# Software-pipelining the HGRN chunk loop of phase_mix: gate computation moved one trip ahead, projection matmuls interleaved with score levels

A Trainium2 kernel in raw Bass, reviewed for correctness before it was run.

## The reference

~~~python
import jax, jax.numpy as jnp
from jax import lax
import numpy as np
D_MODEL = 1024
BATCH = 1
SEQ = 1024
DEPTH = 1
N_META = 16
CHUNK = 128
HGRN_HEADS = 4
HGRN_HEAD_DIM = 128
HGRN_WIDTH = HGRN_HEADS * HGRN_HEAD_DIM
CONV_GROUPS = 4
CONV_WIDTH_CH = 512
CONV_K = 3
MIX_WIDTH = HGRN_WIDTH + CONV_WIDTH_CH
IN_PROJ_WIDTH = 4 * HGRN_WIDTH + 3 * CONV_WIDTH_CH
N_EXPERTS = 64
TOP_K = 8
EXPERT_FF = 256
SHARED_FF = 256
ROUTED_SCALE = 2.5
EXPERT_BLOCK = 128
EPS = 1e-6
kernel_name = 'hymba_hgrn2_shortconv_moe'
def rmsnorm(x, g):
    xf = x.astype(jnp.float32)
    y = xf * lax.rsqrt(jnp.mean(xf * xf, axis=-1, keepdims=True) + EPS)
    return (y * g.astype(jnp.float32)).astype(x.dtype)
def group_rmsnorm(x, g, n_groups):
    shp = x.shape
    xf = x.astype(jnp.float32).reshape(shp[:-1] + (n_groups, shp[-1] // n_groups))
    y = xf * lax.rsqrt(jnp.mean(xf * xf, axis=-1, keepdims=True) + EPS)
    return (y.reshape(shp) * g.astype(jnp.float32)).astype(x.dtype)
def hgrn2_mixer(q, f_pre, i_val, g_out, lb, norm_g):
    bsz, t_len, _ = q.shape
    lb = lb.astype(jnp.float32)
    z = f_pre.astype(jnp.float32)
    log_f = jnp.log(lb + (1.0 - lb) * jax.nn.sigmoid(z))
    k = (1.0 - lb) * jax.nn.sigmoid(-z)
    pad = CHUNK - N_META
    def to_chunks(a):
        a = jnp.pad(a.astype(jnp.float32), ((0, 0), (pad, 0), (0, 0)))
        n = a.shape[1] // CHUNK
        return a.reshape(bsz, n, CHUNK, HGRN_HEADS, HGRN_HEAD_DIM).transpose(1, 0, 3, 2, 4)
    qc, kc, vc, lfc = to_chunks(q), to_chunks(k), to_chunks(i_val), to_chunks(log_f)
    causal = jnp.tril(jnp.ones((CHUNK, CHUNK), dtype=bool))
    def step(state, inp):
        qb, kb, vb, lfb = inp
        b = jnp.cumsum(lfb, axis=2)
        diff = b[:, :, :, None, :] - b[:, :, None, :, :]
        decay = jnp.exp(jnp.where(causal[:, :, None], diff, -jnp.inf))
        scores = jnp.einsum('bhtd,bhsd,bhtsd->bhts', qb, kb, decay)
        o = (jnp.einsum('bhts,bhsv->bhtv', scores, vb)
             + jnp.einsum('bhtd,bhdv->bhtv', qb * jnp.exp(b), state))
        b_last = b[:, :, -1:, :]
        state = (jnp.exp(b_last[:, :, 0, :])[..., None] * state
                 + jnp.einsum('bhsd,bhsv->bhdv', kb * jnp.exp(b_last - b), vb))
        return state, o
    s0 = jnp.zeros((bsz, HGRN_HEADS, HGRN_HEAD_DIM, HGRN_HEAD_DIM), jnp.float32)
    _, o = lax.scan(step, s0, (qc, kc, vc, lfc))
    n = o.shape[0]
    o = o.transpose(1, 0, 3, 2, 4).reshape(bsz, n * CHUNK, HGRN_WIDTH)[:, pad:]
    o = group_rmsnorm(o, norm_g, HGRN_HEADS) * jax.nn.silu(g_out.astype(jnp.float32))
    return o.astype(q.dtype)
def short_conv_mixer(b_gate, c_gate, v, conv_w, norm_g):
    u = c_gate * v
    y = lax.conv_general_dilated(
        u, conv_w[:, None, :].astype(u.dtype), window_strides=(1,),
        padding=[(CONV_K - 1, 0)], dimension_numbers=('NWC', 'WIO', 'NWC'),
        feature_group_count=CONV_WIDTH_CH)
    return group_rmsnorm(b_gate * y, norm_g, CONV_GROUPS)
def swiglu(x, w_gate, w_up, w_down):
    return (jax.nn.silu(x @ w_gate) * (x @ w_up)) @ w_down
def moe_ffn(xn, w_router, router_bias, w_gate_e, w_up_e, w_down_e, w_gate_s, w_up_s, w_down_s):
    bsz, t_len, d = xn.shape
    xt = xn.reshape(-1, d)
    n_tok = xt.shape[0]
    scores = jax.nn.sigmoid((xt @ w_router).astype(jnp.float32))
    _, top_idx = lax.top_k(scores + router_bias.astype(jnp.float32), TOP_K)
    top_s = jnp.take_along_axis(scores, top_idx, axis=-1)
    gates = top_s / jnp.sum(top_s, axis=-1, keepdims=True) * ROUTED_SCALE
    m = n_tok * TOP_K
    flat_e = top_idx.reshape(-1)
    flat_tok = jnp.repeat(jnp.arange(n_tok, dtype=jnp.int32), TOP_K)
    flat_g = gates.reshape(-1)
    order = jnp.argsort(flat_e, stable=True)
    e_sorted, tok_sorted, g_sorted = flat_e[order], flat_tok[order], flat_g[order]
    counts = jnp.bincount(flat_e, length=N_EXPERTS)
    starts = jnp.cumsum(counts) - counts
    padded = (counts + EXPERT_BLOCK - 1) // EXPERT_BLOCK * EXPERT_BLOCK
    pad_ends = jnp.cumsum(padded)
    pad_starts = pad_ends - padded
    dest = pad_starts[e_sorted] + jnp.arange(m, dtype=jnp.int32) - starts[e_sorted]
    n_blocks = -(-m // EXPERT_BLOCK) + N_EXPERTS
    rows = n_blocks * EXPERT_BLOCK
    src_tok = jnp.zeros((rows,), jnp.int32).at[dest].set(tok_sorted)
    row_gate = jnp.zeros((rows,), jnp.float32).at[dest].set(g_sorted)
    block_expert = jnp.minimum(
        jnp.searchsorted(pad_ends, jnp.arange(n_blocks) * EXPERT_BLOCK, side='right'),
        N_EXPERTS - 1)
    def expert_block(args):
        tok_idx, g, e = args
        xb = xt[tok_idx]
        yb = swiglu(xb, w_gate_e[e], w_up_e[e], w_down_e[e])
        return yb * g[:, None].astype(yb.dtype)
    y_rows = lax.map(expert_block, (src_tok.reshape(n_blocks, EXPERT_BLOCK),
                                    row_gate.reshape(n_blocks, EXPERT_BLOCK),
                                    block_expert))
    routed = jnp.zeros_like(xt).at[src_tok].add(y_rows.reshape(rows, d))
    shared = swiglu(xt, w_gate_s, w_up_s, w_down_s)
    return (routed + shared).reshape(bsz, t_len, d)
def setup_inputs(seed: int = 0) -> dict:
    key = jax.random.key(seed)
    ks = jax.random.split(key, 20)
    nrm = jax.random.normal
    return {
        'x': nrm(ks[0], (BATCH, SEQ, D_MODEL), jnp.float32),
        'meta_tokens': nrm(ks[1], (N_META, D_MODEL), jnp.float32),
        'norm_mix_g': 1.0 + 0.02 * nrm(ks[2], (DEPTH, D_MODEL), jnp.float32),
        'w_in': nrm(ks[3], (DEPTH, D_MODEL, IN_PROJ_WIDTH), jnp.float32) * D_MODEL ** -0.5,
        'lb_table': 0.5 * nrm(ks[4], (DEPTH + 1, HGRN_WIDTH), jnp.float32),
        'hgrn_norm_g': 1.0 + 0.02 * nrm(ks[5], (DEPTH, HGRN_WIDTH), jnp.float32),
        'conv_w': nrm(ks[6], (DEPTH, CONV_K, CONV_WIDTH_CH), jnp.float32) * CONV_K ** -0.5,
        'conv_norm_g': 1.0 + 0.02 * nrm(ks[7], (DEPTH, CONV_WIDTH_CH), jnp.float32),
        'w_out': nrm(ks[8], (DEPTH, MIX_WIDTH, D_MODEL), jnp.float32) * MIX_WIDTH ** -0.5,
        'norm_ffn_g': 1.0 + 0.02 * nrm(ks[9], (DEPTH, D_MODEL), jnp.float32),
        'w_router': nrm(ks[10], (DEPTH, D_MODEL, N_EXPERTS), jnp.float32) * D_MODEL ** -0.5,
        'router_bias': 0.01 * nrm(ks[11], (DEPTH, N_EXPERTS), jnp.float32),
        'w_gate_e': nrm(ks[12], (DEPTH, N_EXPERTS, D_MODEL, EXPERT_FF), jnp.float32) * D_MODEL ** -0.5,
        'w_up_e': nrm(ks[13], (DEPTH, N_EXPERTS, D_MODEL, EXPERT_FF), jnp.float32) * D_MODEL ** -0.5,
        'w_down_e': nrm(ks[14], (DEPTH, N_EXPERTS, EXPERT_FF, D_MODEL), jnp.float32) * EXPERT_FF ** -0.5,
        'w_gate_s': nrm(ks[15], (DEPTH, D_MODEL, SHARED_FF), jnp.float32) * D_MODEL ** -0.5,
        'w_up_s': nrm(ks[16], (DEPTH, D_MODEL, SHARED_FF), jnp.float32) * D_MODEL ** -0.5,
        'w_down_s': nrm(ks[17], (DEPTH, SHARED_FF, D_MODEL), jnp.float32) * SHARED_FF ** -0.5,
        'norm_final_g': 1.0 + 0.02 * nrm(ks[18], (D_MODEL,), jnp.float32),
    }
def reference(x, meta_tokens, norm_mix_g, w_in, lb_table, hgrn_norm_g, conv_w, conv_norm_g,
              w_out, norm_ffn_g, w_router, router_bias, w_gate_e, w_up_e, w_down_e,
              w_gate_s, w_up_s, w_down_s, norm_final_g):
    bsz = x.shape[0]
    meta = jnp.broadcast_to(meta_tokens.astype(x.dtype)[None], (bsz, N_META, D_MODEL))
    h = jnp.concatenate([meta, x], axis=1)
    lower_bounds = jnp.cumsum(jax.nn.softmax(lb_table.astype(jnp.float32), axis=0), axis=0)
    split_at = np.cumsum([HGRN_WIDTH] * 4 + [CONV_WIDTH_CH] * 3)[:-1].tolist()
    for l in range(DEPTH):
        xn = rmsnorm(h, norm_mix_g[l])
        proj = xn @ w_in[l]
        q, f_pre, i_val, g_out, b_gate, c_gate, v = jnp.split(proj, split_at, axis=-1)
        y_hgrn = hgrn2_mixer(q, f_pre, i_val, g_out, lower_bounds[l], hgrn_norm_g[l])
        y_conv = short_conv_mixer(b_gate, c_gate, v, conv_w[l], conv_norm_g[l])
        h = h + jnp.concatenate([y_hgrn, y_conv], axis=-1) @ w_out[l]
        h = h + moe_ffn(rmsnorm(h, norm_ffn_g[l]), w_router[l], router_bias[l],
                        w_gate_e[l], w_up_e[l], w_down_e[l],
                        w_gate_s[l], w_up_s[l], w_down_s[l])
    return rmsnorm(h, norm_final_g)[:, N_META:]
_drawn_inputs = setup_inputs
def setup_inputs(seed=0):
    import zlib
    import numpy as np
    out = dict(_drawn_inputs(seed))
    spreads = {}
    factors = {}
    for name, (base, spread) in spreads.items():
        noise = np.random.default_rng([zlib.crc32(name.encode()), seed]).standard_normal(out[name].shape)
        drawn = base * np.exp(spread * noise) if base else spread * noise
        out[name] = __import__('jax').numpy.asarray(drawn.astype(out[name].dtype))
    for name, factor in factors.items():
        out[name] = (out[name] * factor).astype(out[name].dtype)
    return out
~~~

## The kernel before

This version passed the check below.

Parts that the change does not touch are left out, as marked.

~~~python
import concourse.bass as bass
from concourse import mybir
from contextlib import ExitStack
F32 = mybir.dt.float32
F32R = mybir.dt.float32r
I32 = mybir.dt.int32
ALU = mybir.AluOpType
ACT = mybir.ActivationFunctionType
P = 128
D = 1024
KT = D // P
T = 1024
TT = T // P
META = 16
ALL = META + T
HEADS = 4
HW = HEADS * P
E_N = 64
TOPK = 8
FF = 256
EPS = 1e-6
LEVELS = [64, 32, 16, 8, 4, 2, 1]
CAP = 168
CAP1 = CAP - P
ITEMS = E_N + (T * TOPK) // CAP + 3
MORE = -(-T // CAP) - 1
ROUTED_SCALE = 2.5
Z_LOW = -80.0
class Chain:
    def __init__(self, engine, sem):
        self.engine, self.sem, self.base, self.k = engine, sem, 0, 0
    def __call__(self, ins):
        ins.then_inc(self.sem, 1)
        self.k += 1
        self.engine.wait_ge(self.sem, self.base + self.k)
    def enter(self, i, steps):
        self.start = self.base + self.k
        self.steps, self.base, self.k = steps, i * steps + self.start, 0
    def leave(self, turns):
        assert self.k == self.steps, (self.k, self.steps)
        self.base, self.k = self.start + turns * self.steps, 0
def bcast(ap, n):
    return ap.rearrange("p (a o) -> p a o", o=1).to_broadcast([ap.shape[0], ap.shape[1], n])
def setup(nc, ctx, ins, K):
    def sb(name, shape, dt=F32):
        return ctx.enter_context(nc.sbuf_tensor(name, shape, dt))
# ... lines 47 to 53 left out
def phase_norm(nc, ins, K):
    x = ins["x"].rearrange("b (j p) n -> p (b j) n", p=P)
    with ExitStack() as ctx:
        def sb(name, shape, dt=F32):
            return ctx.enter_context(nc.sbuf_tensor(name, shape, dt))
# ... lines 59 to 64 left out
        pt = [ctx.enter_context(nc.psum_tensor(f"pt{i}", [P, 4, P], F32)) for i in range(4)]
        sem = lambda n: ctx.enter_context(nc.semaphore(n))
# ... lines 67 to 148 left out
def phase_mix(nc, ctx_out, ins, K):
    w_in = ins["w_in"].rearrange("l (p t) n -> p (l t) n", t=KT)
    COL_Q, COL_F, COL_I, COL_GB, COL_CV = 0, HW, 2 * HW, 3 * HW, 5 * HW
    def keep(name, shape, dt=F32):
        return ctx_out.enter_context(nc.sbuf_tensor(name, shape, dt))
# ... lines 154 to 157 left out
    with ExitStack() as ctx:
        def sb(name, shape, dt=F32):
            return ctx.enter_context(nc.sbuf_tensor(name, shape, dt))
        def ps(name, shape):
            return ctx.enter_context(nc.psum_tensor(name, shape, F32))
        sem = lambda n: ctx.enter_context(nc.semaphore(n))
        FP = sb("FP", [P, HEADS, ALL])
        VT = sb("VT", [P, TT, HW])
        VM = sb("VM", [META, HW])
# ... lines 167 to 172 left out
        masks = sb("masks", [P, len(LEVELS), HEADS * 64], mybir.dt.int16)
        restart = sb("restart", [P, HEADS, P])
        cw = sb("cw", [P, 3, HEADS])
        tap = sb("tap", [P, 256])
        names = ("Z", "EZ", "SG", "KK", "BB", "QS", "QE", "DK", "KE", "KTS", "VC", "ST", "SCT")
        Z, EZ, SG, KK, BB, QS, QE, DK, KE, KTS, VC, ST, SCT = (sb(n, [P, HEADS, P]) for n in names)
        FV, LF = Z, EZ
        DD, WW = ([spare[:, 2 * D + HW * (2 * k + i):2 * D + HW * (2 * k + i + 1)].rearrange("p (h t) -> p h t", h=HEADS)
                   for i in range(2)] for k in range(2))
        blast = sb("blast", [P, HEADS])
        oml, lb = lbw[:, 3, :], lbw[:, 2, :]
        bank = [ps(f"bank{i}", [P, 512]) for i in range(2)]
        bankm = ps("bankm", [P, 512])
        sc = [ps(f"sc{i}", [P, HEADS * P]) for i in range(2)]
        kt_ps, o_ps, st_ps = ps("kt_ps", [P, HEADS, P]), ps("o_ps", [P, HEADS, P]), ps("st_ps", [P, HEADS, P])
        s_wi, s_lb = sem("wi_in"), sem("lb_in")
        s_w = [sem(f"w_in{i}") for i in range(4)]
        s_wfree = [sem(f"w_free{i}") for i in range(4)]
        s_mm, s_out = sem("projected"), sem("projection_stored")
        s_cst0, s_cst = sem("masks_cleared"), sem("masks_set")
        s_d, s_t = sem("dve_steps"), sem("turns")
# ... lines 194 to 196 left out
        s_cp = sem("chunk_copied")
        s_dd, s_ww0, s_ww, s_s, s_p = sem("decay_logs"), sem("decays"), sem("factors"), sem("scores"), sem("scores_kept")
        s_de, s_ee = sem("end_logs"), sem("end_decays")
        s_ke, s_kt, s_kts = sem("k_end"), sem("k_end_turned"), sem("k_end_stored")
        s_kq = sem("kq_ready")
        s_o, s_oev, s_st, s_stk = sem("o_ready"), sem("o_stored"), sem("state_term"), sem("state_kept")
        block = ctx.enter_context(nc.Block())
        L1, L2 = HEADS, TT
        V_GROUPS = TT + 1
        @block.sync
        def _(sp):
            sp.dma_start(wi[:, :, :], w_in[:, :, COL_I:COL_I + HW]).then_inc(s_wi, 16)
            sp.dma_start(lbt[:, :, :], ins["lb_table"].rearrange("l (h p) -> p l h", p=P),
                         allow_slow_non_contiguous=True).then_inc(s_lb, 16)
            sp.dma_start(cw[:, :, :].rearrange("p k h -> p (k h)"), ins["conv_w"].rearrange("l k (h p) -> p (l k h)", p=P),
                         allow_slow_non_contiguous=True).then_inc(s_vec, 16)
            for k, name in enumerate(("hgrn_norm_g", "conv_norm_g")):
                sp.dma_start(K.ng[:, k, :], ins[name].rearrange("l (h p) -> p (l h)", p=P),
                             allow_slow_non_contiguous=True).then_inc(s_vec, 16)
            with sp.Fori(0, L1) as i:
                for s, col in ((0, COL_F), (1, COL_Q)):
                    sp.wait_ge(s_wfree[s], i + 1)
                    sp.sem_inc(s_t, 1)
                    sp.dma_start(wbuf[s][:, :, :], w_in[:, :, bass.ds(i * P + col, P)]).then_inc(s_w[s], 16)
            with sp.Fori(0, L2) as i:
                for s, col in ((2, COL_CV), (3, COL_GB)):
                    sp.wait_ge(s_wfree[s], i + 1)
                    sp.sem_inc(s_t, 1)
                    sp.dma_start(wbuf[s][:, :, :], w_in[:, :, bass.ds(i * P + col, P)]).then_inc(s_w[s], 16)
        @block.gpsimd
        def _(pool):
            pool.memset(restart[:, :, :], 1.0).then_inc(s_cst0, 1)
            pool.memset(masks[:, :, :], 1).then_inc(s_cst0, 1)
            pool.wait_ge(s_cst0, 2)
            pool.memset(restart[:, :, 0:1], 0.0).then_inc(s_cst, 1)
            for l, half in enumerate(LEVELS):
                n = 64 // half
# ... lines 234 to 241 left out
            for h in range(HEADS):
                stored = V_GROUPS + 5 * L1 + 5 * (HEADS + h)
                C, V = K.CV[:, h, :], K.CV[:, HEADS + h, :]
                y = V[:, META:ALL]
                pool.wait_ge(s_out, stored + 3)
                step(pool.tensor_tensor(C[:, META - 2:ALL], C[:, META - 2:ALL], V[:, META - 2:ALL], ALU.mult))
                step(pool.tensor_scalar(y, C[:, META - 2:ALL - 2], cw[:, 0, h:h + 1], None, ALU.mult))
                for k in (1, 2):
                    for a in range(0, T, 256):
                        u = C[:, META - 2 + k + a:META - 2 + k + a + 256]
                        step(pool.tensor_scalar(tap[:, :], u, cw[:, k, h:h + 1], None, ALU.mult))
                        step(pool.tensor_tensor(y[:, a:a + 256], y[:, a:a + 256], tap[:, :], ALU.add))
                pool.wait_ge(s_out, stored + 5)
                step(pool.tensor_tensor(y, y, K.GB[:, HEADS + h, :], ALU.mult))
        @block.tensor
        def _(pe):
            def group(out, n, lhs, rhs):
                for t in range(KT):
                    last = pe.matmul(out, lhs(t), rhs(t), start=(t == 0), stop=(t == KT - 1))
                last.then_inc(s_mm, 1)
            pe.wait_ge(s_wi, 16)
            for j in range(V_GROUPS):
                if j >= 2:
                    pe.wait_ge(s_out, j - 1)
                n, col = (P, META + j * P) if j < TT else (META, 0)
                group(bank[j % 2][0:n, :], n, lambda t: K.xT[:, t, col:col + n], lambda t: wi[:, t, :])
            def project(s, b, base):
                cols = slice(META + 512 * b, META + 512 * b + 512)
                pe.wait_ge(s_out, base - 1)
                group(bank[b][:, :], 512, lambda t: wbuf[s][:, t, :], lambda t: K.xT[:, t, cols])
            def project_meta(s, base):
                pe.wait_ge(s_out, base - 1)
                group(bankm[:, 0:META], META, lambda t: wbuf[s][:, t, :], lambda t: K.xT[:, t, 0:META])
            pe.wait_ge(s_mm, V_GROUPS)
            for s in range(4):
                pe.sem_inc(s_wfree[s], 1)
            with pe.Fori(0, L1) as i:
                base = i * 5 + V_GROUPS
                pe.wait_ge(s_w[0], i * 16 + 16)
                project_meta(0, base)
                project(0, 0, base + 1)
                project(0, 1, base + 2)
                pe.sem_inc(s_t, 1)
                pe.wait_ge(s_mm, base + 3)
                pe.sem_inc(s_wfree[0], 1)
                pe.wait_ge(s_w[1], i * 16 + 16)
                project(1, 0, base + 3)
                project(1, 1, base + 4)
                pe.wait_ge(s_mm, base + 5)
                pe.sem_inc(s_wfree[1], 1)
            pe.wait_ge(s_ke, 1)
            for h in range(HEADS):
# ... lines 294 to 296 left out
            for h in range(HEADS):
                last = pe.matmul(st_ps[:, h, :], KTS[0:META, h, :], VM[:, h * P:(h + 1) * P], start=True, stop=True)
            last.then_inc(s_st, 1)
            with pe.Fori(0, L2) as i:
                base = i * 5 + V_GROUPS + 5 * L1
                NS = len(LEVELS) + 1
                def level(l):
                    if l == 0:
                        pe.wait_ge(s_kq, i + 1)
                        pe.wait_ge(s_p, i * NS + 1)
                        for h in range(HEADS):
                            last = pe.matmul(sc[0][:, h * P:(h + 1) * P], KK[:, h, :], QS[:, h, :], start=True, stop=True)
                    else:
                        half = LEVELS[l - 1]
                        pe.wait_ge(s_ww, i * len(LEVELS) + l)
                        pe.wait_ge(s_p, i * NS + l)
                        W = WW[l % 2]
                        for h in range(HEADS):
                            late = W[:, h, :].rearrange("p (b z r) -> p b z r", z=2, r=half)[:, :, 1, :]
                            last = pe.matmul(sc[l % 2][:, h * 64:(h + 1) * 64], W[:, h, :], late, start=True, stop=True)
                    last.then_inc(s_s, 1)
                pe.wait_ge(s_w[2], i * 16 + 16)
                project_meta(2, base)
                project(2, 0, base + 1)
                level(0)
                level(1)
                project(2, 1, base + 2)
                pe.wait_ge(s_mm, base + 3)
                pe.sem_inc(s_wfree[2], 1)
                level(2)
                level(3)
                pe.wait_ge(s_w[3], i * 16 + 16)
                project(3, 0, base + 3)
                level(4)
                level(5)
                level(6)
                pe.wait_ge(s_ke, i + 2)
                for h in range(HEADS):
                    last = pe.transpose(kt_ps[:, h, :], KE[:, h, :], K.ident[:, :])
                last.then_inc(s_kt, 1)
                project(3, 1, base + 4)
                pe.wait_ge(s_mm, base + 5)
                pe.sem_inc(s_wfree[3], 1)
                level(7)
                pe.wait_ge(s_kts, i + 2)
                for h in range(HEADS):
                    last = pe.matmul(st_ps[:, h, :], KTS[:, h, :], VC[:, h, :], start=True, stop=True)
                last.then_inc(s_st, 1)
                pe.wait_ge(s_p, i * NS + NS + 1)
                pe.wait_ge(s_stk, i + 1)
                for h in range(HEADS):
                    pe.matmul(o_ps[:, h, :], VC[:, h, :], SCT[:, h, :], start=True, stop=False)
                    last = pe.matmul(o_ps[:, h, :], ST[:, h, :], QE[:, h, :], start=False, stop=True)
                last.then_inc(s_o, 1)
        @block.scalar
        def _(act):
            for j in range(V_GROUPS):
                act.wait_ge(s_mm, j + 1)
                if j < TT:
                    act.copy(VT[:, j, :], bank[j % 2][:, :]).then_inc(s_out, 1)
                else:
                    act.copy(VM[:, :], bank[j % 2][0:META, :]).then_inc(s_out, 1)
            act.wait_ge(s_lbx, 1)
            act.activation(lbw[:, 0:2, :], lbw[:, 0:2, :], ACT.Exp).then_inc(s_lbe, 1)
            def store(base, k, out, src):
                act.wait_ge(s_mm, base + k)
                act.sem_inc(s_t, 1)
                act.copy(out, src).then_inc(s_out, 1)
            with act.Fori(0, L1) as i:
                base = i * 5 + V_GROUPS
                store(base, 1, FP[:, bass.ds(i, 1), 0:META], bankm[:, 0:META])
                store(base, 2, FP[:, bass.ds(i, 1), META:META + 512], bank[0][:, :])
                store(base, 3, FP[:, bass.ds(i, 1), META + 512:ALL], bank[1][:, :])
                store(base, 4, K.QO[:, bass.ds(i, 1), 0:512], bank[0][:, :])
                store(base, 5, K.QO[:, bass.ds(i, 1), 512:T], bank[1][:, :])
            def logs(n, turn):
                act.wait_ge(s_zz, turn)
                act.activation(EZ[:, :, 0:n], Z[:, :, 0:n], ACT.Exp, scale=-1.0).then_inc(s_ez, 1)
                act.wait_ge(s_fv, turn)
                act.activation(LF[:, :, 0:n], FV[:, :, 0:n], ACT.Ln).then_inc(s_lf, 1)
            logs(META, 1)
            act.wait_ge(s_de, 1)
            act.activation(DK[:, :, 0:META], DK[:, :, 0:META], ACT.Exp).then_inc(s_ee, 1)
            act.wait_ge(s_kt, 1)
            act.copy(KTS[0:META, :, :], kt_ps[0:META, :, :]).then_inc(s_kts, 1)
            with act.Fori(0, L2) as i:
                base = i * 5 + V_GROUPS + 5 * L1
                act.wait_ge(s_oev, i + 1)
                act.sem_inc(s_t, 1)
                act.copy(QS[:, :, :], K.QO[:, :, bass.ds(i * P, P)]).then_inc(s_cp, 1)
                act.copy(VC[:, :, :].rearrange("p h v -> p (h v)"), VT[:, bass.ds(i, 1), :]).then_inc(s_cp, 1)
                logs(P, i + 2)
                store(base, 1, K.CV[:, bass.ds(i, 1), 0:META], bankm[:, 0:META])
                act.wait_ge(s_de, i + 2)
                act.activation(DK[:, :, :], DK[:, :, :], ACT.Exp)
                act.activation(QE[:, :, :], BB[:, :, :], ACT.Exp).then_inc(s_ee, 1)
                def decays(l):
                    act.wait_ge(s_dd, i * len(LEVELS) + l + 1)
                    if l >= 2:
                        act.wait_ge(s_s, i * (len(LEVELS) + 1) + l)
                    act.activation(WW[(l + 1) % 2][:, :, :], DD[l % 2][:, :, :], ACT.Exp).then_inc(s_ww0, 1)
                decays(0)
                store(base, 2, K.CV[:, bass.ds(i, 1), META:META + 512], bank[0][:, :])
                decays(1)
                decays(2)
                store(base, 3, K.CV[:, bass.ds(i, 1), META + 512:ALL], bank[1][:, :])
                decays(3)
                decays(4)
                store(base, 4, K.GB[:, bass.ds(i, 1), 0:512], bank[0][:, :])
                decays(5)
                decays(6)
                act.wait_ge(s_kt, i + 2)
                act.copy(KTS[:, :, :], kt_ps[:, :, :]).then_inc(s_kts, 1)
                store(base, 5, K.GB[:, bass.ds(i, 1), 512:T], bank[1][:, :])
                act.wait_ge(s_o, i + 1)
                act.sem_inc(s_t, 1)
                act.copy(K.QO[:, :, bass.ds(i * P, P)], o_ps[:, :, :]).then_inc(s_oev, 1)
        @block.vector
        def _(dve):
            step = Chain(dve, s_d)
            tt, ts, stt = nc.vector.tensor_tensor, nc.vector.tensor_scalar, nc.vector.scalar_tensor_tensor
            dve.wait_ge(s_lb, 16)
            step(tt(lbw[:, 4, :], lbt[:, 0, :], lbt[:, 1, :], ALU.max))
            tt(lbw[:, 0, :], lbt[:, 0, :], lbw[:, 4, :], ALU.subtract)
            tt(lbw[:, 1, :], lbt[:, 1, :], lbw[:, 4, :], ALU.subtract).then_inc(s_lbx, 1)
            dve.wait_ge(s_lbe, 1)
            step(tt(lbw[:, 4, :], lbw[:, 0, :], lbw[:, 1, :], ALU.add))
            step(nc.vector.reciprocal(lbw[:, 4, :], lbw[:, 4, :]))
            step(tt(lbw[:, 2, :], lbw[:, 0, :], lbw[:, 4, :], ALU.mult))
            step(ts(lbw[:, 3, :], lbw[:, 2, :], -1.0, 1.0, ALU.mult, ALU.add))
            def gates(n, src, turn):
                step(ts(Z[:, :, 0:n], src, Z_LOW, None, ALU.max))
                dve.sem_inc(s_zz, 1)
                dve.wait_ge(s_ez, turn)
                step(ts(SG[:, :, 0:n], EZ[:, :, 0:n], 1.0, None, ALU.add))
                step(nc.vector.reciprocal(SG[:, :, 0:n], SG[:, :, 0:n]))
                tt(FV[:, :, 0:n], SG[:, :, 0:n], bcast(oml, n), ALU.mult)
                step(tt(KK[:, :, 0:n], EZ[:, :, 0:n], SG[:, :, 0:n], ALU.mult))
                tt(FV[:, :, 0:n], FV[:, :, 0:n], bcast(lb, n), ALU.add).then_inc(s_fv, 1)
                step(tt(KK[:, :, 0:n], KK[:, :, 0:n], bcast(oml, n), ALU.mult))
                dve.wait_ge(s_lf, turn)
            def end_log(n):
                step(tt(DK[:, :, 0:n], BB[:, :, n - 1:n].to_broadcast([P, HEADS, n]), BB[:, :, 0:n], ALU.subtract))
                dve.sem_inc(s_de, 1)
            dve.wait_ge(s_out, V_GROUPS + 5 * L1)
            dve.wait_ge(s_cst, 1 + len(LEVELS))
            gates(META, FP[:, :, 0:META], 1)
            for h in range(HEADS):
                last = nc.vector.tensor_tensor_scan(BB[:, h, 0:META], restart[:, h, 0:META], LF[:, h, 0:META], 0.0,
                                                    ALU.mult, ALU.add)
            step(last)
            end_log(META)
            dve.wait_ge(s_ee, 1)
            step(tt(KE[:, :, 0:META], KK[:, :, 0:META], DK[:, :, 0:META], ALU.mult))
            dve.sem_inc(s_ke, 1)
            dve.wait_ge(s_st, 1)
            step(nc.vector.tensor_copy(ST[:, :, :], st_ps[:, :, :]))
            dve.sem_inc(s_stk, 1)
            dve.sem_inc(s_oev, 1)
            dve.sem_inc(s_p, 1)
            def halves(x, half):
                v = x.rearrange("p h (b z r) -> p (h b) z r", z=2, r=half)
                return v[:, :, 0, :], v[:, :, 1, :]
            with dve.Fori(0, L2) as i:
                step.enter(i, 18)
                NL = len(LEVELS)
                dve.wait_ge(s_oev, i + 1)
                dve.sem_inc(s_t, 1)
                gates(P, FP[:, :, bass.ds(i * P + META, P)], i + 2)
                step(nc.vector.tensor_tensor_scan(BB[:, :, :].rearrange("p h t -> p (h t)"),
                                                  restart[:, :, :].rearrange("p h t -> p (h t)"),
                                                  LF[:, :, :].rearrange("p h t -> p (h t)"), 0.0, ALU.mult, ALU.add))
                dve.wait_ge(s_cp, i * 2 + 2)
                dve.sem_inc(s_kq, 1)
                end_log(P)
                def logs(l):
                    half = LEVELS[l]
                    n = HEADS * 64 // half
                    (b0, b1), (d0, d1) = halves(BB[:, :, :], half), halves(DD[l % 2], half)
                    ref = b0[:, :, half - 1:half].to_broadcast([P, n, half])
                    tt(d0, ref, b0, ALU.subtract)
                    tt(d1, b1, ref, ALU.subtract).then_inc(s_dd, 1)
                def factors(l):
                    half = LEVELS[l]
                    w0, w1 = halves(WW[(l + 1) % 2], half)
                    dve.wait_ge(s_ww0, i * NL + l + 1)
                    tt(w0, w0, halves(KK[:, :, :], half)[0], ALU.mult)
                    tt(w1, w1, halves(QS[:, :, :], half)[1], ALU.mult).then_inc(s_ww, 1)
                def keep_scores(l):
# ... lines 486 to 492 left out
                    dve.sem_inc(s_p, 1)
                logs(0)
                logs(1)
                dve.wait_ge(s_s, i * (NL + 1) + 1)
                step(tt(SCT[:, :, :], sc[0][:, :].rearrange("p (h t) -> p h t", h=HEADS),
                        K.ident[:, :].rearrange("p (o t) -> p o t", o=1).to_broadcast([P, HEADS, P]), ALU.mult))
                dve.sem_inc(s_p, 1)
                dve.wait_ge(s_ee, i + 2)
                step(nc.vector.tensor_copy(blast[:, :].rearrange("p (h o) -> p h o", o=1), QE[:, :, P - 1:P]))
                tt(QE[:, :, :], QE[:, :, :], QS[:, :, :], ALU.mult)
                step(tt(KE[:, :, :], KK[:, :, :], DK[:, :, :], ALU.mult))
                dve.sem_inc(s_ke, 1)
                for l in range(NL):
                    factors(l)
                    if l + 2 < NL:
                        logs(l + 2)
                    if l >= 1:
                        keep_scores(l - 1)
                keep_scores(NL - 1)
                dve.wait_ge(s_st, i + 2)
                dve.wait_ge(s_o, i + 1)
                for h in range(HEADS):
                    last = stt(ST[:, h, :], ST[:, h, :], blast[:, h:h + 1], st_ps[:, h, :], ALU.mult, ALU.add)
                step(last)
                dve.sem_inc(s_stk, 1)
            step.leave(L2)
def phase_out(nc, ins, K, h2_d, xn2_d):
    w_out = ins["w_out"].rearrange("l (c p) n -> p (l c) n", p=P)
    x = ins["x"].rearrange("b (j p) n -> p (b j) n", p=P)
    G, YC = K.GB[:, 0:HEADS, :], K.CV[:, HEADS:2 * HEADS, META:ALL]
    with ExitStack() as ctx:
        def sb(name, shape, dt=F32):
            return ctx.enter_context(nc.sbuf_tensor(name, shape, dt))
        def ps(name, shape):
            return ctx.enter_context(nc.psum_tensor(name, shape, F32))
        sem = lambda n: ctx.enter_context(nc.semaphore(n))
        wo = sb("wo", [P, KT, D])
        gffn = sb("gffn", [P, D])
        H = [sb(f"H{i}", [P, D]) for i in range(2)]
        X2 = [sb(f"X2{i}", [P, D]) for i in range(2)]
        sg = [sb(f"sg{i}", [P, D]) for i in range(2)]
        zrow = sb("zrow", [P, D])
        Y = [sb(f"Y{i}", [P, 2 * HEADS, P]) for i in range(2)]
        SQ = sb("SQ", [P, 2 * HEADS, P])
        RT = [sb(f"RT{i}", [P, 2 * HEADS, P]) for i in range(2)]
# ... lines 538 to 577 left out
        def _(pe):
            def means(j):
# ... lines 580 to 582 left out
                for k in range(2):
                    last = pe.matmul(ms[k][:, :, :].rearrange("p h t -> p (h t)"), K.ones[:, :],
                                     SQ[:, HEADS * k:HEADS * k + HEADS, :].rearrange("p h t -> p (h t)"), start=True, stop=True)
                last.then_inc(s_ms, 1)
            def turn(j):
                pe.wait_ge(s_x2, j + 1)
                if j:
# ... lines 590 to 596 left out
            for j in range(TT):
# ... lines 598 to 600 left out
                for half in range(2):
                    if half == 1 and j + 2 < TT:
                        means(j + 2)
                    if j == 0:
# ... lines 605 to 609 left out
                if j:
                    turn(j - 1)
            turn(TT - 1)
        @block.scalar
        def _(act):
# ... lines 615 to 631 left out
            def keep(j):
                act.wait_ge(s_t2, j + 1)
                for k in range(2):
                    last = act.copy(K.xT[:, 4 * k:4 * k + 4, j * P:j * P + P], tr[k][:, :, :])
                last.then_inc(s_e2, 1)
            for j in range(2):
# ... lines 638 to 653 left out
        def _(dve):
# ... lines 655 to 659 left out
            def mix(j):
                dve.wait_ge(s_rt, j + 1)
                if j >= 2:
                    dve.wait_ge(s_op, j - 1)
                y, R, cols = Y[j % 2], RT[j % 2], slice(j * P, j * P + P)
                step(nc.vector.reciprocal(R[:, :, :], R[:, :, :]))
                step(tt(y[:, 0:HEADS, :], K.QO[:, :, cols], R[:, 0:HEADS, :], ALU.mult))
                for h in range(HEADS):
                    stt(y[:, HEADS + h, :], YC[:, h, cols], K.ng[:, 1, h:h + 1], R[:, HEADS + h, :], ALU.mult, ALU.mult)
                tt(y[:, 0:HEADS, :], y[:, 0:HEADS, :], G[:, :, cols], ALU.mult).then_inc(s_y, 1)
            dve.wait_ge(s_gate, HEADS)
            mix(0)
# ... lines 672 to 688 left out
def phase_route(nc, ins, K, h2_d, acc_d, tbl_d):
    NE = TT * E_N
    with ExitStack() as ctx:
        def sb(name, shape, dt=F32):
            return ctx.enter_context(nc.sbuf_tensor(name, shape, dt))
        def ps(name, shape):
            return ctx.enter_context(nc.psum_tensor(name, shape, F32))
        sem = lambda n: ctx.enter_context(nc.semaphore(n))
# ... lines 697 to 701 left out
        MS = sb("MS", [P, TT, E_N])
# ... lines 703 to 721 left out
        LT = sb("LT", [E_N, T])
        sgs = sb("sgs", [P, 512])
        H = [sb(f"HH{i}", [P, D]) for i in range(2)]
# ... lines 725 to 743 left out
        def _(sp):
            sp.dma_start(wr[:, :, :], ins["w_router"].rearrange("l (p t) n -> p (l t) n", t=KT)).then_inc(s_w, 16)
            sp.dma_start(bias[:, :], ins["router_bias"].to_broadcast([P, E_N])).then_inc(s_w, 16)
            sp.dma_start(wgs[:, :, :], ins["w_gate_s"].rearrange("l (p t) n -> p (l t) n", t=KT)).then_inc(s_ws, 16)
            sp.dma_start(wus[:, :, :], ins["w_up_s"].rearrange("l (p t) n -> p (l t) n", t=KT)).then_inc(s_ws, 16)
# ... lines 749 to 766 left out
        def _(pool):
            pool.memset(before[:, :], 1.0).then_inc(s_k0, 1)
            pool.memset(fill[:, :, 1:2], 0.0).then_inc(s_fi, 1)
            pool.iota(fill[:, :, 0], [[1, CAP]], base=T, channel_multiplier=0, allow_small_or_imprecise_dtypes=True).then_inc(s_fi, 1)
            pool.memset(zero[:, :], 0.0).then_inc(s_k, 1)
            pool.iota(e0[:, :], [[CAP, E_N]], base=0, channel_multiplier=0, allow_small_or_imprecise_dtypes=True).then_inc(s_k, 1)
            pool.iota(pidx[:, :], [[0, 1]], base=0, channel_multiplier=1, allow_small_or_imprecise_dtypes=True).then_inc(s_k, 1)
            pool.iota(exrow[:, 0:E_N], [[1, E_N]], base=0, channel_multiplier=0, allow_small_or_imprecise_dtypes=True).then_inc(s_k, 1)
            pool.iota(twos[:, :], [[2, 32]], base=0, channel_multiplier=0, allow_small_or_imprecise_dtypes=True).then_inc(s_k, 1)
            pool.iota(pay[:, :, :, 0], [[P, TT], [0, TOPK]], base=0, channel_multiplier=1,
                      allow_small_or_imprecise_dtypes=True).then_inc(s_k, 1)
            pool.wait_ge(s_k0, 1)
            pool.affine_select(out=before[:, :], in_=before[:, :], compare_op=ALU.is_gt, fill=0.0,
# ... lines 780 to 788 left out
        def _(pe):
            pe.wait_ge(s_w, 32)
            for b in range(2):
                for t in range(KT):
# ... lines 793 to 819 left out
            pe.wait_ge(s_ex, 1)
            pe.matmul(tp[0:1, 0:ITEMS - E_N], tex[:, 0:1], K.ident[:, 0:ITEMS - E_N], start=True, stop=True).then_inc(s_er, 1)
            hidden(1, 0)
            hidden(1, 1)
# ... lines 824 to 853 left out
        def _(dve):
# ... lines 855 to 865 left out
            dve.wait_ge(s_k, 7)
            dve.wait_ge(s_w, 32)
            dve.wait_ge(s_sc, 1)
            step(tt(BI[:, :, :], SC[:, :, :], over_tiles(bias), ALU.add))
# ... lines 870 to 938 left out
def phase_experts(nc, ins, K, xn2_d, acc_d):
# ... lines 940 to 942 left out
    with ExitStack() as ctx:
        def sb(name, shape, dt=F32):
            return ctx.enter_context(nc.sbuf_tensor(name, shape, dt))
        def ps(name, shape):
            return ctx.enter_context(nc.psum_tensor(name, shape, F32))
        sem = lambda n: ctx.enter_context(nc.semaphore(n))
        two = range(2)
        WR = [[sb(f"WR{i}{k}", [P, KT * FF]) for k in range(3)] for i in two]
        WH = [[sb(f"WH{i}{k}", [P, KT * FF], F32R) for k in range(3)] for i in two]
        WL = [[sb(f"WL{i}{k}", [P, KT * FF], F32R) for k in range(3)] for i in two]
        XG = [(sb(f"XG{i}", [P, D]), sb(f"XH{i}", [CAP1, D])) for i in two]
        XS = [sb(f"XS{i}", [P, KT, 2, CAP], F32R) for i in two]
        GS, US, SS, HF = (sb(n, [P, 2, CAP]) for n in ("GS", "US", "SS", "HF"))
        HH = [sb(f"hidh{i}", [P, 2, 2 * P], F32R) for i in two]
        HL = [sb(f"hidr{i}", [P, 2, 2 * P], F32R) for i in two]
        YE = (sb("YE", [P, D]), sb("YF", [CAP1, D]))
# ... lines 959 to 976 left out
        LIMIT = ITEMS // 2 - 1
        WIDE = KT * FF
        PIECES = [(0, 0, WIDE), (1, 0, WIDE // 2), (1, WIDE // 2, WIDE)]
        NP = len(PIECES)
# ... lines 981 to 1011 left out
        def _(pool):
            def gather(q, n, first):
                for r in two:
                    pool.tensor_copy(gi[q][r][:, :], K.idx[r][:, bass.ds(n, 1)]).then_inc(s_pi, 1)
                pool.wait_ge(s_pi, first + 2)
                pool.sem_inc(turn["pool"], 1)
                for r in two:
                    pool.indirect_dma_start(XG[q][r][:, :], None, xn2_d, bass.IndirectOffsetOnAxis(ap=gi[q][r][:, :], axis=0)) \
                        .then_inc(s_g[q], 16)
            def add_rows(i, q, copies, ahead):
                n = i * 2 + q
                pool.wait_ge(s_ya, n * 4 + 5)
                pool.sem_inc(turn["pool"], 1)
                for r in two:
                    pool.tensor_copy(si[q][r][:, :], K.idx[r][:, bass.ds(n, 1)]).then_inc(s_pi, 1)
                pool.wait_ge(s_pi, copies + 2)
                pool.sem_inc(turn["pool"], 1)
                for r in two:
                    pool.indirect_dma_start(acc_d, bass.IndirectOffsetOnAxis(ap=si[q][r][:, :], axis=0), YE[r][:, :], None,
                                            compute_op=ALU.add).then_inc(s_ad, 16)
                if ahead:
                    pool.wait_ge(s_g[q], i * 32 + 64)
# ... lines 1034 to 1038 left out
                pool.sem_inc(s_free, 1)
            def gates(i, q):
                for r in two:
                    last = pool.tensor_copy(gt[q][r][:, :], K.gate[r][:, bass.ds(i * 2 + q, 1)])
# ... lines 1043 to 1065 left out
        def _(pe):
# ... lines 1067 to 1086 left out
            def down(q, n, g):
# ... lines 1088 to 1100 left out
                last.then_inc(s_y, 1)
            def turn_(i, q, ahead):
                n = i * 2 + q
                if ahead >= 1:
# ... lines 1105 to 1138 left out
        def _(act):
# ... lines 1140 to 1151 left out
            def keep(c, q, n):
                act.wait_ge(s_tp, n * 3 + c + 1)
                tiles = slice(3 * c, min(3 * c + 3, KT))
                act.activation(XS[q][:, tiles, 0, :], xp[c % 2][:, 0:tiles.stop - tiles.start, :], ACT.Copy).then_inc(s_xh, 1)
            def sigmoid(f, n):
                act.wait_ge(s_gk, n * 4 + 2 * f + 2)
                act.activation(SS[:, f, :], GS[:, f, :], ACT.Sigmoid).then_inc(s_ss, 1)
            def turn_(i, q, ahead):
                n = i * 2 + q
                for k in range(3):
# ... lines 1162 to 1201 left out
        def _(dve):
# ... lines 1203 to 1218 left out
            def total(out, g, n):
                dve.wait_ge(s_gu, n * 4 + g + 1)
                step(nc.vector.tensor_copy(out, gu[g][:, 1, :]))
                tt(out, out, gu[g][:, 0, :], ALU.add).then_inc(s_gk, 1)
            def hidden(f, q, n):
                dve.wait_ge(s_ss, n * 2 + f + 1)
# ... lines 1225 to 1230 left out
                tt(HL[q][:, f, 0:CAP], HF[:, f, :], HH[q][:, f, 0:CAP].bitcast(F32), ALU.subtract).then_inc(s_he, 1)
            def turn_(i, q, ahead):
                n, o = i * 2 + q, 1 - q
                if ahead >= 2:
# ... lines 1235 to 1278 left out
def phase_final(nc, ins, K, acc_d, out):
    with ExitStack() as ctx:
        def sb(name, shape, dt=F32):
            return ctx.enter_context(nc.sbuf_tensor(name, shape, dt))
        sem = lambda n: ctx.enter_context(nc.semaphore(n))
        A = [sb(f"A{j}", [P, D]) for j in range(TT)]
# ... lines 1285 to 1293 left out
        def _(sp):
# ... lines 1295 to 1298 left out
            for j in range(TT):
                sp.wait_ge(s_o, j + 1)
                sp.dma_start(outv[:, j, :], A[j][:, :]).then_inc(s_out, 16)
            sp.wait_ge(s_out, 16 * TT)
        @block.scalar
        def _(act):
# ... lines 1305 to 1319 left out
def build(nc, ins, out):
    h2_d = nc.dram_tensor("h2_rows", (T + CAP, D), F32, kind="Internal").ap()
    xn2_d = nc.dram_tensor("xn2_rows", (T + CAP, D), F32, kind="Internal").ap()
    acc_d = nc.dram_tensor("acc_rows", (T + CAP, D), F32, kind="Internal").ap()
    tbl_d = nc.dram_tensor("slot_table", (ITEMS * CAP, 2), F32, kind="Internal").ap()
    class Kept:
        pass
    K = Kept()
    with ExitStack() as ctx:
        setup(nc, ctx, ins, K)
        with ExitStack() as wide:
            K.xT = wide.enter_context(nc.sbuf_tensor("xT", [P, KT, ALL], F32))
# ... lines 1332 to 1338 left out
_INS = ["x", "meta_tokens", "norm_mix_g", "w_in", "lb_table", "hgrn_norm_g", "conv_w", "conv_norm_g", "w_out", "norm_ffn_g",
        "w_router", "router_bias", "w_gate_e", "w_up_e", "w_down_e", "w_gate_s", "w_up_s", "w_down_s", "norm_final_g"]
def kernel(**inputs):
# ... lines 1342 to 1346 left out
    for name in _INS:
        a = np.ascontiguousarray(inputs[name])
        arrays[f"in_{name}"] = a
        ins[name] = nc.dram_tensor(f"in_{name}", a.shape, mybir.dt.from_np(a.dtype), kind="ExternalInput").ap()
    out = nc.dram_tensor("out_0", (1, T, D), F32, kind="ExternalOutput").ap()
# ... lines 1352 to 1355 left out
~~~

## The change

The change shortens the critical path of the second loop of `phase_mix`. The gate arithmetic for chunk i+1 (clamp, exp, sigmoid, log) is spread over idle places of trip i, with the first chunk's gates done before the loop and the last trip peeled as `turn(L2 - 1, False)`. On the tensor engine the remaining three projection groups are cut into single matmuls by a generator and dealt out between the score levels. The scalar engine's stores and exponentials are reordered to match, and the product that becomes `KK` is parked in `SG` because `KK` is still in use by the current chunk.

~~~diff
--- before.py
+++ after.py
@@ -314,35 +314,53 @@
                         for h in range(HEADS):
                             late = W[:, h, :].rearrange("p (b z r) -> p b z r", z=2, r=half)[:, :, 1, :]
                             last = pe.matmul(sc[l % 2][:, h * 64:(h + 1) * 64], W[:, h, :], late, start=True, stop=True)
                     last.then_inc(s_s, 1)
+                def pieces():
+                    for s, blk, k in ((2, 1, 2), (3, 0, 3), (3, 1, 4)):
+                        pe.wait_ge(s_out, base + k - 1)
+                        if (s, blk) == (3, 0):
+                            pe.wait_ge(s_w[3], i * 16 + 16)
+                        cols = slice(META + 512 * blk, META + 512 * blk + 512)
+                        for t in range(KT):
+                            last = pe.matmul(bank[blk][:, :], wbuf[s][:, t, :], K.xT[:, t, cols], start=(t == 0), stop=(t == KT - 1))
+                            if t == KT - 1:
+                                last.then_inc(s_mm, 1)
+                            yield
+                rest = pieces()
+                def project_some(n):
+                    for _ in range(n):
+                        next(rest)
                 pe.wait_ge(s_w[2], i * 16 + 16)
                 project_meta(2, base)
                 project(2, 0, base + 1)
                 level(0)
                 level(1)
-                project(2, 1, base + 2)
+                project_some(3)
+                level(2)
+                project_some(3)
+                level(3)
+                project_some(3)
+                level(4)
                 pe.wait_ge(s_mm, base + 3)
                 pe.sem_inc(s_wfree[2], 1)
-                level(2)
-                level(3)
-                pe.wait_ge(s_w[3], i * 16 + 16)
-                project(3, 0, base + 3)
-                level(4)
+                project_some(3)
                 level(5)
+                project_some(3)
                 level(6)
+                project_some(2)
                 pe.wait_ge(s_ke, i + 2)
                 for h in range(HEADS):
                     last = pe.transpose(kt_ps[:, h, :], KE[:, h, :], K.ident[:, :])
                 last.then_inc(s_kt, 1)
-                project(3, 1, base + 4)
-                pe.wait_ge(s_mm, base + 5)
-                pe.sem_inc(s_wfree[3], 1)
                 level(7)
+                project_some(7)
                 pe.wait_ge(s_kts, i + 2)
                 for h in range(HEADS):
                     last = pe.matmul(st_ps[:, h, :], KTS[:, h, :], VC[:, h, :], start=True, stop=True)
                 last.then_inc(s_st, 1)
+                pe.wait_ge(s_mm, base + 5)
+                pe.sem_inc(s_wfree[3], 1)
                 pe.wait_ge(s_p, i * NS + NS + 1)
                 pe.wait_ge(s_stk, i + 1)
                 for h in range(HEADS):
                     pe.matmul(o_ps[:, h, :], VC[:, h, :], SCT[:, h, :], start=True, stop=False)
@@ -368,25 +386,28 @@
                 store(base, 2, FP[:, bass.ds(i, 1), META:META + 512], bank[0][:, :])
                 store(base, 3, FP[:, bass.ds(i, 1), META + 512:ALL], bank[1][:, :])
                 store(base, 4, K.QO[:, bass.ds(i, 1), 0:512], bank[0][:, :])
                 store(base, 5, K.QO[:, bass.ds(i, 1), 512:T], bank[1][:, :])
-            def logs(n, turn):
+            def exp_z(n, turn):
                 act.wait_ge(s_zz, turn)
                 act.activation(EZ[:, :, 0:n], Z[:, :, 0:n], ACT.Exp, scale=-1.0).then_inc(s_ez, 1)
+            def log_f(n, turn):
                 act.wait_ge(s_fv, turn)
                 act.activation(LF[:, :, 0:n], FV[:, :, 0:n], ACT.Ln).then_inc(s_lf, 1)
-            logs(META, 1)
+            exp_z(META, 1)
+            log_f(META, 1)
             act.wait_ge(s_de, 1)
             act.activation(DK[:, :, 0:META], DK[:, :, 0:META], ACT.Exp).then_inc(s_ee, 1)
             act.wait_ge(s_kt, 1)
             act.copy(KTS[0:META, :, :], kt_ps[0:META, :, :]).then_inc(s_kts, 1)
-            with act.Fori(0, L2) as i:
+            exp_z(P, 2)
+            log_f(P, 2)
+            def turn(i, ahead):
                 base = i * 5 + V_GROUPS + 5 * L1
                 act.wait_ge(s_oev, i + 1)
                 act.sem_inc(s_t, 1)
                 act.copy(QS[:, :, :], K.QO[:, :, bass.ds(i * P, P)]).then_inc(s_cp, 1)
                 act.copy(VC[:, :, :].rearrange("p h v -> p (h v)"), VT[:, bass.ds(i, 1), :]).then_inc(s_cp, 1)
-                logs(P, i + 2)
                 store(base, 1, K.CV[:, bass.ds(i, 1), 0:META], bankm[:, 0:META])
                 act.wait_ge(s_de, i + 2)
                 act.activation(DK[:, :, :], DK[:, :, :], ACT.Exp)
                 act.activation(QE[:, :, :], BB[:, :, :], ACT.Exp).then_inc(s_ee, 1)
@@ -395,23 +416,30 @@
                     if l >= 2:
                         act.wait_ge(s_s, i * (len(LEVELS) + 1) + l)
                     act.activation(WW[(l + 1) % 2][:, :, :], DD[l % 2][:, :, :], ACT.Exp).then_inc(s_ww0, 1)
                 decays(0)
+                decays(1)
                 store(base, 2, K.CV[:, bass.ds(i, 1), META:META + 512], bank[0][:, :])
-                decays(1)
                 decays(2)
+                decays(3)
+                if ahead:
+                    exp_z(P, i + 3)
+                decays(4)
                 store(base, 3, K.CV[:, bass.ds(i, 1), META + 512:ALL], bank[1][:, :])
-                decays(3)
-                decays(4)
-                store(base, 4, K.GB[:, bass.ds(i, 1), 0:512], bank[0][:, :])
                 decays(5)
                 decays(6)
+                store(base, 4, K.GB[:, bass.ds(i, 1), 0:512], bank[0][:, :])
                 act.wait_ge(s_kt, i + 2)
                 act.copy(KTS[:, :, :], kt_ps[:, :, :]).then_inc(s_kts, 1)
+                if ahead:
+                    log_f(P, i + 3)
                 store(base, 5, K.GB[:, bass.ds(i, 1), 512:T], bank[1][:, :])
                 act.wait_ge(s_o, i + 1)
                 act.sem_inc(s_t, 1)
                 act.copy(K.QO[:, :, bass.ds(i * P, P)], o_ps[:, :, :]).then_inc(s_oev, 1)
+            with act.Fori(0, L2 - 1) as i:
+                turn(i, True)
+            turn(L2 - 1, False)
         @block.vector
         def _(dve):
             step = Chain(dve, s_d)
             tt, ts, stt = nc.vector.tensor_tensor, nc.vector.tensor_scalar, nc.vector.scalar_tensor_tensor
@@ -423,50 +451,58 @@
             step(tt(lbw[:, 4, :], lbw[:, 0, :], lbw[:, 1, :], ALU.add))
             step(nc.vector.reciprocal(lbw[:, 4, :], lbw[:, 4, :]))
             step(tt(lbw[:, 2, :], lbw[:, 0, :], lbw[:, 4, :], ALU.mult))
             step(ts(lbw[:, 3, :], lbw[:, 2, :], -1.0, 1.0, ALU.mult, ALU.add))
-            def gates(n, src, turn):
+            def clamp(n, src):
                 step(ts(Z[:, :, 0:n], src, Z_LOW, None, ALU.max))
                 dve.sem_inc(s_zz, 1)
+            def sigmoid(n, turn):
                 dve.wait_ge(s_ez, turn)
                 step(ts(SG[:, :, 0:n], EZ[:, :, 0:n], 1.0, None, ALU.add))
                 step(nc.vector.reciprocal(SG[:, :, 0:n], SG[:, :, 0:n]))
-                tt(FV[:, :, 0:n], SG[:, :, 0:n], bcast(oml, n), ALU.mult)
-                step(tt(KK[:, :, 0:n], EZ[:, :, 0:n], SG[:, :, 0:n], ALU.mult))
+            def gate(n):
+                step(tt(FV[:, :, 0:n], SG[:, :, 0:n], bcast(oml, n), ALU.mult))
                 tt(FV[:, :, 0:n], FV[:, :, 0:n], bcast(lb, n), ALU.add).then_inc(s_fv, 1)
-                step(tt(KK[:, :, 0:n], KK[:, :, 0:n], bcast(oml, n), ALU.mult))
+                step(tt(SG[:, :, 0:n], EZ[:, :, 0:n], SG[:, :, 0:n], ALU.mult))
+            def sums(n, turn):
+                step(tt(KK[:, :, 0:n], SG[:, :, 0:n], bcast(oml, n), ALU.mult))
                 dve.wait_ge(s_lf, turn)
+                for h in range(HEADS) if n < P else ():
+                    last = nc.vector.tensor_tensor_scan(BB[:, h, 0:n], restart[:, h, 0:n], LF[:, h, 0:n], 0.0, ALU.mult, ALU.add)
+                if n == P:
+                    last = nc.vector.tensor_tensor_scan(BB[:, :, :].rearrange("p h t -> p (h t)"),
+                                                        restart[:, :, :].rearrange("p h t -> p (h t)"),
+                                                        LF[:, :, :].rearrange("p h t -> p (h t)"), 0.0, ALU.mult, ALU.add)
+                step(last)
             def end_log(n):
                 step(tt(DK[:, :, 0:n], BB[:, :, n - 1:n].to_broadcast([P, HEADS, n]), BB[:, :, 0:n], ALU.subtract))
                 dve.sem_inc(s_de, 1)
             dve.wait_ge(s_out, V_GROUPS + 5 * L1)
             dve.wait_ge(s_cst, 1 + len(LEVELS))
-            gates(META, FP[:, :, 0:META], 1)
-            for h in range(HEADS):
-                last = nc.vector.tensor_tensor_scan(BB[:, h, 0:META], restart[:, h, 0:META], LF[:, h, 0:META], 0.0,
-                                                    ALU.mult, ALU.add)
-            step(last)
+            clamp(META, FP[:, :, 0:META])
+            sigmoid(META, 1)
+            gate(META)
+            sums(META, 1)
             end_log(META)
             dve.wait_ge(s_ee, 1)
             step(tt(KE[:, :, 0:META], KK[:, :, 0:META], DK[:, :, 0:META], ALU.mult))
             dve.sem_inc(s_ke, 1)
+            clamp(P, FP[:, :, META:META + P])
+            sigmoid(P, 2)
+            gate(P)
             dve.wait_ge(s_st, 1)
             step(nc.vector.tensor_copy(ST[:, :, :], st_ps[:, :, :]))
             dve.sem_inc(s_stk, 1)
             dve.sem_inc(s_oev, 1)
             dve.sem_inc(s_p, 1)
             def halves(x, half):
                 v = x.rearrange("p h (b z r) -> p (h b) z r", z=2, r=half)
                 return v[:, :, 0, :], v[:, :, 1, :]
-            with dve.Fori(0, L2) as i:
-                step.enter(i, 18)
+            def turn(i, ahead):
                 NL = len(LEVELS)
                 dve.wait_ge(s_oev, i + 1)
                 dve.sem_inc(s_t, 1)
-                gates(P, FP[:, :, bass.ds(i * P + META, P)], i + 2)
-                step(nc.vector.tensor_tensor_scan(BB[:, :, :].rearrange("p h t -> p (h t)"),
-                                                  restart[:, :, :].rearrange("p h t -> p (h t)"),
-                                                  LF[:, :, :].rearrange("p h t -> p (h t)"), 0.0, ALU.mult, ALU.add))
+                sums(P, i + 2)
                 dve.wait_ge(s_cp, i * 2 + 2)
                 dve.sem_inc(s_kq, 1)
                 end_log(P)
                 def logs(l):
@@ -507,16 +543,26 @@
                     if l + 2 < NL:
                         logs(l + 2)
                     if l >= 1:
                         keep_scores(l - 1)
+                    if ahead and l == 1:
+                        clamp(P, FP[:, :, bass.ds(i * P + (META + P), P)])
+                    if ahead and l == 3:
+                        sigmoid(P, i + 3)
+                    if ahead and l == 4:
+                        gate(P)
                 keep_scores(NL - 1)
                 dve.wait_ge(s_st, i + 2)
                 dve.wait_ge(s_o, i + 1)
                 for h in range(HEADS):
                     last = stt(ST[:, h, :], ST[:, h, :], blast[:, h:h + 1], st_ps[:, h, :], ALU.mult, ALU.add)
                 step(last)
                 dve.sem_inc(s_stk, 1)
-            step.leave(L2)
+            with dve.Fori(0, L2 - 1) as i:
+                step.enter(i, 19)
+                turn(i, True)
+            step.leave(L2 - 1)
+            turn(L2 - 1, False)
 def phase_out(nc, ins, K, h2_d, xn2_d):
     w_out = ins["w_out"].rearrange("l (c p) n -> p (l c) n", p=P)
     x = ins["x"].rearrange("b (j p) n -> p (b j) n", p=P)
     G, YC = K.GB[:, 0:HEADS, :], K.CV[:, HEADS:2 * HEADS, META:ALL]
~~~

## The check

The check is the build for the chip, then a run in the instruction-level simulator with its race detector on. The run must end, and the outputs must be finite and agree with the reference within bounds. The ways it can end:

A. it passes
B. a data race: two accesses to the same memory (SBUF, PSUM or DRAM) that nothing orders, a PSUM bank conflict among them
C. a semaphore race: a wait that different increments can meet, or an increment or clear that is not ordered with a wait and can change what the wait sees
D. deadlock or hang: instructions wait on each other for ever, whether the build finds the cycle, the simulator stops, or the run times out
E. NaN or inf turns up in an output or on the way
F. wrong values: finite, but they differ from the reference by more than the check allows
G. a read of memory that was never written or still holds another tile's data, or an access out of bounds
H. the build refuses the kernel: no space, an operand or instruction that the hardware rules do not allow, or a check of the builder such as low-precision accumulation
I. the chip stops the program with an error

## The review, before the run

**Least trusted place: `gate`, against `log_f`.** The line `FV, LF = Z, EZ` is unchanged, so `LF` is the same memory as `EZ`.

The old `gates` ran `step(tt(KK, EZ, SG))` before the instruction that carries `.then_inc(s_fv, 1)`. The last read of `EZ` was therefore complete before ACT could pass `act.wait_ge(s_fv, turn)` and overwrite `EZ` with the logarithm.

The new order is:
- `step(tt(FV, SG, oml))`
- `tt(FV, FV, lb).then_inc(s_fv, 1)`
- `step(tt(SG[...], EZ[...], SG[...], ALU.mult))`

The read of `EZ` now follows the increment that releases ACT. The `step` on that read makes only DVE wait, on `s_d`, which ACT never looks at.

Does some other edge order the pair?
- **Inside the loop, yes.** `log_f(P, i + 3)` follows `act.wait_ge(s_kt, i + 2)`. The PE transposes follow `level(6)`, which waits for `s_ww >= 7i+6`, and that comes from `factors(5)`. DVE issues `factors(5)` after the l == 4 `gate` has stepped.
- **Before the loop, no.** ACT runs `exp_z(META, 1)` and then `log_f(META, 1)`. Its only wait between them is `s_fv >= 1`. DVE's read of `EZ[:, :, 0:16]` and ACT's write of `LF[:, :, 0:16]` are unordered.
- **The first full chunk repeats it.** `exp_z(P, 2)` and `log_f(P, 2)` stand directly together, so all 128 columns per head are exposed.

The engines run independently unless a semaphore joins them, as the Trainium skill's "The Big Picture" page states. If ACT wins, `SG` becomes log(f)·sigmoid and `KK` is wrong. Even if DVE wins in simulated time, no happens-before edge exists for a race detector.

**Other suspicions, closed:**
- **Generator count:** there are 3 groups × 8 = 24 pieces. `project_some` takes 3+3+3+3+3+2+7 = 24, so nothing is left over and nothing is exhausted.
- **Projection banks:** the waits `base + k - 1` for k = 2, 3, 4 equal the old ones. `bank[1]` is refilled only after store 3 and `bank[0]` only after store 2. The open groups share no bank with `sc`, `kt_ps` or `st_ps`.
- **Weight buffers:** `s_wfree[2]` rises after `s_mm >= base+3` and `s_wfree[3]` after `base+5`. The `s_w[3]` wait comes before the first use.
- **Step count:** sums 2, end_log 1, SCT 1, blast 1, KE 1, keep_scores 7, ST 1, clamp 1, sigmoid 2, gate 2. The sum is 19, as in `step.enter(i, 19)`. `leave(L2 - 1)` covers seven trips.
- **Turn numbers:** `s_zz`, `s_ez`, `s_fv` and `s_lf` reach 1 for meta, 2 for chunk 0 and i+3 in trip i (0..6), ending at 9. The peeled trip's `sums(P, 9)` matches.
- **Deadlock:** `exp_z` needs the l == 1 clamp, which needs `level(1)`. `sigmoid` at l == 3 needs `exp_z`, which stands after `decays(3)`. `decays(6)` needs `level(5)`. Store 4 needs group `base+4`, which follows `level(6)` and is not blocked by ACT. `s_kts` precedes the state matmul. No cycle was found.
- **`Z` reuse:** `clamp` comes after `sums` has waited for `s_lf`, so ACT has finished reading `FV`.
- **`EZ` rewritten by `exp_z`:** `s_zz` rises after the scan that reads `LF` has stepped.
- **`SG`:** it is read by `sums` with a step before the next `sigmoid` writes it.
- **`KK`:** it is rewritten only after `s_oev`, when all readers of the trip have finished.
- **Bounds:** the last look-ahead is i = 6, columns 912 to 1039 of 1040.
- **Numerics:** the product order is unchanged.
- **Build:** the peeled trip passes plain integers to `bass.ds`, with the same shapes as before.

Chances: A 5%, B 88%, C 1%, D 2%, E 0.5%, F 1.5%, G 0.5%, H 1%, I 0.5%.

Forecast: B.

## The result

The version failed with a data race.

~~~text
RaceCondition: Single-core race (core 0)
WRITE(EZ) without proper synchronization with prior op READ(EZ) which is DVE instruction #40, but this WRITE is only synchronized with DVE instructions through #39.
Prior Instruction I-1215 : DVE TensorTensor out=[dt.float32@SG_set:[[512, 128], [128, 4], [1, 16]]] in=[dt.float32@EZ_set:[[512, 128], [128, 4], [1, 16]], dt.float32@SG_set:[[512, 128], [128, 4], [1, 16]]] op=AluOpType.mult  update:S[dve_steps]++1
Current Instruction I-986 : ACT Activation wait:S[f_ready]>=1 out=[dt.float32@EZ_set:[[512, 128], [128, 4], [1, 16]]] in=[dt.float32@Z_set:[[512, 128], [128, 4], [1, 16]], 0, 1, 0] func=ActivationFunctionType.Ln  update:S[log_f]++1
~~~

## The repair

A later version passed the same check. Against the failing version:

~~~diff
--- before.py
+++ after.py
@@ -455,20 +455,20 @@
             def clamp(n, src):
                 step(ts(Z[:, :, 0:n], src, Z_LOW, None, ALU.max))
                 dve.sem_inc(s_zz, 1)
             def sigmoid(n, turn):
                 dve.wait_ge(s_ez, turn)
                 step(ts(SG[:, :, 0:n], EZ[:, :, 0:n], 1.0, None, ALU.add))
                 step(nc.vector.reciprocal(SG[:, :, 0:n], SG[:, :, 0:n]))
             def gate(n):
                 step(tt(FV[:, :, 0:n], SG[:, :, 0:n], bcast(oml, n), ALU.mult))
+                step(tt(SG[:, :, 0:n], EZ[:, :, 0:n], SG[:, :, 0:n], ALU.mult))
                 tt(FV[:, :, 0:n], FV[:, :, 0:n], bcast(lb, n), ALU.add).then_inc(s_fv, 1)
-                step(tt(SG[:, :, 0:n], EZ[:, :, 0:n], SG[:, :, 0:n], ALU.mult))
             def sums(n, turn):
                 step(tt(KK[:, :, 0:n], SG[:, :, 0:n], bcast(oml, n), ALU.mult))
                 dve.wait_ge(s_lf, turn)
                 for h in range(HEADS) if n < P else ():
                     last = nc.vector.tensor_tensor_scan(BB[:, h, 0:n], restart[:, h, 0:n], LF[:, h, 0:n], 0.0, ALU.mult, ALU.add)
                 if n == P:
                     last = nc.vector.tensor_tensor_scan(BB[:, :, :].rearrange("p h t -> p (h t)"),
                                                         restart[:, :, :].rearrange("p h t -> p (h t)"),
                                                         LF[:, :, :].rearrange("p h t -> p (h t)"), 0.0, ALU.mult, ALU.add)
~~~

## Why

**The fault.** Two buffers carry two names each: `FV, LF = Z, EZ`. The logarithm that ACT writes to `LF` therefore overwrites the exponential that DVE still knows as `EZ`.

In the old `gates`, the product `step(tt(KK[:, :, 0:n], EZ[:, :, 0:n], SG[:, :, 0:n], ALU.mult))` stood before the addition that carries `.then_inc(s_fv, 1)`. Its `step` made DVE wait until the product was complete. When `s_fv` rose, the last read of `EZ` was over.

The change moved that product behind the signal. `gate` now runs in this order:

- `SG` is multiplied by `oml` into `FV`, with a `step`.
- `tt(FV[:, :, 0:n], FV[:, :, 0:n], bcast(lb, n), ALU.add).then_inc(s_fv, 1)` releases ACT.
- `step(tt(SG[:, :, 0:n], EZ[:, :, 0:n], SG[:, :, 0:n], ALU.mult))` reads `EZ`.

ACT waits in `log_f` with `act.wait_ge(s_fv, turn)` and then writes `LF`. That wait covers DVE only up to the addition. The `step` on the product holds DVE alone, because ACT never waits on `s_d`.

**The message, matched to the code.** The current instruction is an ACT `Ln` from `Z_set` to `EZ_set`, waiting on `S[f_ready]>=1`. This is `log_f(META, 1)`, since the free dimension is 16 and the wait value is 1.

The prior instruction is the DVE multiply of `EZ` by `SG` into `SG`, with `update:S[dve_steps]++1`. This is the product in `gate(META)`. The tool says that the write is synchronized through #39 and that the read is #40. This fits the two neighbouring lines: the signalling addition, then the product.

**Where the fault reaches.** `exp_z(P, 2)` and `log_f(P, 2)` stand together before the loop and have the same gap over 128 columns per head. The run stopped at the meta call, so no run shows that second pair. Inside the loop the read is ordered by another path. `log_f(P, i + 3)` follows `act.wait_ge(s_kt, i + 2)`; the transposes behind it follow `level(6)`; that waits for `factors(5)`, which DVE issues after the `gate` of l == 4.

**The repair.** It swaps two lines of `gate`, so that the product and its `step` stand before the addition with `.then_inc(s_fv, 1)`. DVE now issues the addition only after the product has finished. ACT's wait on `s_fv` therefore covers the last read of `EZ`, in every call and every trip.

Overwriting `SG` that early is safe. The earlier multiply into `FV` has already read it under its own `step`, and the addition does not use it. `gate` still has two steps, so `step.enter(i, 19)` still holds.

This is a cure and not a silencing, because the missing order is now in the semaphore chain. Before the loop ACT's logarithm now waits for one more DVE instruction; inside the loop `log_f` already stood behind the wait on `s_kt`, which comes after the whole `gate`.

The diff holds nothing else, and the later version passed. The split projections, the peeled last trip, the ACT reordering and the look-ahead were all kept and are not part of the fault.

**Not settled.** No run shows whether ACT would have overtaken the read in time, or what output error that would have given.

## On a chip

Harm is possible: ACT may overwrite `EZ` with the logarithm while DVE is still reading it, and the parked product, and through it `KK`, would then be wrong. This rests on the code and on the Trainium skill's "The Big Picture" page, by which engines run in parallel and only semaphores order them. Whether the timing lets ACT catch up on a chip is shown by nothing here.

## The review in hindsight

The review forecast B and named the pair that the tool reported. The deciding step was to read `FV, LF = Z, EZ`, a line outside the diff, next to the moved product: "The read of `EZ` now follows the increment that releases ACT." It then asked which semaphore the `step` raises and saw that ACT never waits on `s_d`.

It also asked whether some other edge orders the pair, separately for the calls inside and before the loop. That placed the exposure at the two calls before the loop, and the tool's 16-column shapes match the first of them.

The closed suspicions are consistent with the later version, which kept all of that code and passed. No real flaw shows.

## What to carry to other kernels

When a change moves an instruction past the one that carries a `.then_inc`, list every buffer that the moved instruction reads or writes, and check whether the engine released by that increment touches any of them. Resolve aliases first, since two names for one buffer hide the conflict in the diff. A wait that holds only the issuing engine does not hold another engine that an earlier increment has already released; it helps that engine when the releasing increment is issued after the wait, as in the repair. Check the calls before a loop separately, because a path that orders the pair inside the loop may not exist there.
